# A change to a kernel

A Trainium2 kernel in raw Bass. Each change is traced through the code before it is run; then its result is given, and at the end why.

## The inputs

From the reference program:

~~~python
D_MODEL = 1024
BATCH = 1
SEQ = 256
DEPTH = 1
DEC_BATCH = 1
DEC_SEQ = 64
PAST_LEN = 128
CHUNK = 64
SSM_HEADS = 16
SSM_HEAD_DIM = 64
D_SSM = SSM_HEADS * SSM_HEAD_DIM
SSM_GROUPS = 2
D_STATE = 128
CONV_W = 4
D_CONV = D_SSM + 2 * SSM_GROUPS * D_STATE
SSD_CHUNK = CHUNK
ATT_HEADS = 8
ATT_HEAD_DIM = 64
D_ATT = ATT_HEADS * ATT_HEAD_DIM
LEFT_CHUNKS = 8
ATT_LEFT = LEFT_CHUNKS * CHUNK
BAND = ATT_LEFT + CHUNK
REL_CLIP = 128
ATT_SCALE = ATT_HEAD_DIM ** -0.5
D_MIX = D_SSM + D_ATT
D_IN_PROJ = D_SSM + D_CONV + SSM_HEADS + 3 * D_ATT
N_EXPERTS = 32
TOP_K = 4
D_FF = D_MODEL
SWIGLU_ALPHA = 1.702
SWIGLU_LIMIT = 7.0
MOE_BLOCK = 128
EPS = 1e-5
kernel_name = "hybrid_ssd_chunkattn_moe_stream_step"
_drawn_inputs = setup_inputs
def setup_inputs(seed: int = 0) -> dict:
    key = jax.random.key(seed)
    ks = jax.random.split(key, 25)
    f32 = jnp.float32
    nrm = lambda k, shape, s: jax.random.normal(k, shape, f32) * s
    att_rows = min(ATT_LEFT, PAST_LEN)
    dt0 = jnp.exp(jax.random.uniform(ks[10], (DEPTH, SSM_HEADS), f32, math.log(1e-3), math.log(1e-1)))
    return {
        'x_prompt': nrm(ks[0], (BATCH, SEQ, D_MODEL), 1.0),
        'x_sample': nrm(ks[1], (DEC_BATCH, DEC_SEQ, D_MODEL), 1.0),
        'cache_k': nrm(ks[2], (DEPTH, DEC_BATCH, att_rows, ATT_HEADS, ATT_HEAD_DIM), 1.0),
        'cache_v': nrm(ks[3], (DEPTH, DEC_BATCH, att_rows, ATT_HEADS, ATT_HEAD_DIM), 1.0),
        'state_conv': nrm(ks[4], (DEPTH, DEC_BATCH, CONV_W - 1, D_CONV), 1.0),
        'state_ssm': nrm(ks[5], (DEPTH, DEC_BATCH, SSM_HEADS, SSM_HEAD_DIM, D_STATE), 0.1),
        'norm_mix_g': 1.0 + nrm(ks[6], (DEPTH, D_MODEL), 0.02),
        'w_in': nrm(ks[7], (DEPTH, D_MODEL, D_IN_PROJ), D_MODEL ** -0.5),
        'conv_w': nrm(ks[8], (DEPTH, CONV_W, D_CONV), CONV_W ** -0.5),
        'conv_b': nrm(ks[9], (DEPTH, D_CONV), 0.02),
        'dt_bias': dt0 + jnp.log(-jnp.expm1(-dt0)),
        'a_log': jnp.log(jax.random.uniform(ks[11], (DEPTH, SSM_HEADS), f32, 1.0, 16.0)),
        'd_skip': 1.0 + nrm(ks[12], (DEPTH, SSM_HEADS), 0.1),
        'ssm_norm_g': 1.0 + nrm(ks[13], (DEPTH, D_SSM), 0.02),
        'att_norm_g': 1.0 + nrm(ks[14], (DEPTH, D_ATT), 0.02),
        'rel_bias_table': nrm(ks[15], (DEPTH, ATT_HEADS, 2 * REL_CLIP + 1), 0.1),
        'w_out': nrm(ks[16], (DEPTH, D_MIX, D_MODEL), D_MIX ** -0.5),
        'norm_ffn_g': 1.0 + nrm(ks[17], (DEPTH, D_MODEL), 0.02),
        'w_router': nrm(ks[18], (DEPTH, D_MODEL, N_EXPERTS), D_MODEL ** -0.5),
        'b_router': nrm(ks[19], (DEPTH, N_EXPERTS), 0.01),
        'w_gate_up': nrm(ks[20], (DEPTH, N_EXPERTS, D_MODEL, 2 * D_FF), D_MODEL ** -0.5),
        'b_gate_up': nrm(ks[21], (DEPTH, N_EXPERTS, 2 * D_FF), 0.02),
        'w_down': nrm(ks[22], (DEPTH, N_EXPERTS, D_FF, D_MODEL), D_FF ** -0.5),
        'b_down': nrm(ks[23], (DEPTH, N_EXPERTS, D_MODEL), 0.02),
        'norm_final_g': 1.0 + nrm(ks[24], (D_MODEL,), 0.02),
    }
def setup_inputs(seed=0):
    import zlib
    import numpy as np
    out = dict(_drawn_inputs(seed))
    spreads = {}
    factors = {'b_gate_up': 6.84, 'b_down': 7.736, 'norm_final_g': 2.837}
    for name, (base, spread) in spreads.items():
        noise = np.random.default_rng([zlib.crc32(name.encode()), seed]).standard_normal(out[name].shape)
        drawn = base * np.exp(spread * noise) if base else spread * noise
        out[name] = jnp.asarray(drawn.astype(out[name].dtype))
    for name, factor in factors.items():
        out[name] = (out[name] * factor).astype(out[name].dtype)
    return out
~~~

## The kernel

This version passes the check below. Parts that the changes do not touch are left out, as marked.

~~~python
import numpy as np
import concourse.bass as bass
from concourse import mybir
from contextlib import ExitStack
D = 1024
SP, SS = 256, 64
HEADS, P_HEAD, NSTATE, GROUPS = 16, 64, 128, 2
D_SSM = HEADS * P_HEAD
D_CONV = D_SSM + 2 * GROUPS * NSTATE
TAPS = 4
AH, AD = 8, 64
D_ATT = AH * AD
# ... lines 13 to 16 left out
NE, TOPK, F = 32, 4, 1024
# ... lines 18 to 20 left out
ROWS = [128, 128, 64]
NT = 3
# ... lines 23 to 25 left out
TC = 320
# ... lines 27 to 33 left out
HALF = 512
# ... lines 35 to 44 left out
MAX_BLOCKS = NE + TC * TOPK // CAP
# ... lines 46 to 49 left out
def build(nc, x_prompt, x_sample, cache_k, cache_v, state_conv, state_ssm,
# ... lines 51 to 61 left out
    with ctx:
# ... lines 63 to 68 left out
        r2 = sb("r2", [128, 2584])
# ... lines 70 to 72 left out
        r6 = sb("r6", [128, 4096])
# ... lines 74 to 76 left out
        pg = sb("pg", [128, NE, 2 * NT])
        pcur = sb("pcur", [128, NT])
        gprev = sb("gprev", [128, NT])
        bej = sb("bej", [128, 3])
        before = sb("before", [1, NE], i32)
# ... lines 82 to 93 left out
        place = sb("place", [128, 128 * NT], f32r)
# ... lines 95 to 98 left out
        yy2 = sb("yy2", [128, 2, HALF], f32r)
        def view(region, at, *dims):
            n = int(np.prod(dims))
            v = region[:, at:at + n]
            if len(dims) == 2:
                return v.rearrange("p (a b) -> p a b", b=dims[1])
            if len(dims) == 3:
                return v.rearrange("p (a b c) -> p a b c", b=dims[1], c=dims[2])
            return v
# ... lines 108 to 120 left out
        xn = view(r3, 0, NT, D)
# ... lines 122 to 139 left out
        bias = view(r6, 0, AH, 256)
# ... lines 141 to 167 left out
        gates4 = view(r6, 3584, NT, 4, NE)
# ... lines 169 to 178 left out
        n_few, n_many = view(spare, 18 * NE + 3, 1), view(spare, 18 * NE + 4, 1)
        b_gu = view(r5, 0, 2, D)
# ... lines 181 to 186 stand in the diff
        identb = sb("identb", [128, 128], bf16)
        stack = sb("stack", [128, NE])
# ... lines 189 to 192 left out
        iota = sb("iota", [128, TC + 1])
        rank = iota[:, 1:TC + 1]
# ... lines 195 to 211 left out
        stat = sb("stat", [128, 24])
# ... lines 213 to 219 left out
        PS = ctx.enter_context(nc.psum_tensor("PS", [128, 8, 512], f32))
        table_d = nc.dram_tensor("bias_table_clipped", (AH, 383), f32)
        names = """consts gain_in head_in late_in eps_ready par_mm par_ready cvhist_in ext_out bias_in sraw_in gfin_in ssq xnorm
            hT_mm hT_ready hist_mm hist_ev ck_mm ck_ready sraw_mm sraw_ev proj_mm proj_ev conv_done silu_done dt_mm t2_mm t2_dve
            dtc_ready ln_done cst_ready cst_mm cso_ready cso_out vt_out kt_out key_mm key_ev lane_mm lane_ev dau_ready seg_mm seg_exp gt_mm
            gm_ready ed_ready m_ready xw_ready y_mm y_ev yb_free hst_mm hst_ev sout_out sqrt2 rec2 mixn turn_mm mixS_ready
            qk_mm mx_ready exp_ready pT_mm pT_ready pv_mm o_ready sqrt5 att_mm mixA_ready out_mm out_ev
# ... lines 227 to 233 stand in the diff
        x_in = [sem(f"x_in{t}") for t in range(NT)]
        xres_in = [sem(f"xres_in{t}") for t in range(NT)]
        w_full = [sem(f"w_full{i}") for i in range(SLOTS)]
        block = ctx.enter_context(nc.Block())
        def bank(b, rows=128):
            return PS[0:rows, b, :]
        def bc(ap, *shape):
            return ap.to_broadcast(list(shape))
# ... lines 242 to 248 left out
        def _(sp):
            def load(slot, k, src):
                sp.dma_start(ring[:, slot, :].rearrange("p (k n) -> p k n", k=k), src).then_inc(w_full[slot], 16)
            def wait_used(i):
                if i < 3:
                    sp.wait_ge(s["proj_mm"], 4 * i + 4)
                elif i < 5:
                    sp.wait_ge(s["proj_mm"], 12 + NT * (i - 2))
                elif i < N_IN:
                    sp.wait_ge(s["lane_mm"], (LANE_Q, LANE_K, LANE_V)[i - 5])
                elif i < N_IN + 2:
                    sp.wait_ge(s["out_mm"], SSD_PARTS)
                else:
                    sp.wait_ge(s["out_mm"], OUT_PARTS)
            for t in range(2):
                sp.dma_start(x[:, t, :], x_prompt[0, 128 * t:128 * t + 128, :]).then_inc(x_in[t], 16)
            sp.dma_start(x[0:SS, 2, :], x_sample[0, :, :]).then_inc(x_in[2], 16)
# ... lines 266 to 274 left out
            def load_expert(e, c):
# ... lines 276 to 280 left out
                if c == GU_CHUNKS - 1:
                    slot = ring[:, EXPERT_SLOT[c], :].rearrange("p (k n) -> p k n", k=k)
                    sp.dma_start(slot[:, 0:1, :], rows[:, h, k0:k0 + 1, :]).then_inc(w_full[EXPERT_SLOT[c]], 16)
                    sp.dma_start(slot[:, 1:2, :], rows[:, h, k0 + 1:k0 + 2, :]).then_inc(last_half_full, 16)
                else:
                    load(EXPERT_SLOT[c], k, rows[:, h, k0:k0 + k, :])
            for c in range(GU_CHUNKS + DN_CHUNKS):
# ... lines 288 to 290 left out
                if c == 1:
                    sp.wait_ge(s["ext_out"], 17)
                    sp.wait_ge(s["seg_mm"], 6)
                    sp.wait_ge(s["y_mm"], 5)
                    for q in range(4):
                        sp.dma_start(bias[:, 2 * q:2 * q + 2, :], bass.AP(
                            table_d, head_of(q // 2, 2 * (q % 2)) * 383, [[1, 128], [2 * 383, 2], [1, 256]]))\
                            .then_inc(s["bias_in"], 16)
            sp.wait_ge(s["order_ready"], 1)
            used = ["gs_used", "gs_used1", "gs_used2", "gu_mm", "ds_used", "d_mm"]
            with sp.Fori(1, NE) as n:
                e = sp.value_load(order[0:1, bass.ds(n, 1)], min_val=0, max_val=NE - 1)
                first = sp.value_load(before[0:1, bass.ds(n, 1)], min_val=1, max_val=MAX_BLOCKS)
                for c in range(GU_CHUNKS + DN_CHUNKS):
                    sp.wait_ge(s[used[c]], first)
                    load_expert(e, c)
            for t in range(2):
# ... lines 308 to 315 stand in the diff
            sp.wait_ge(s["sout_out"], 2 * 16)
        @block.gpsimd
        def _(pool):
            g = nc.gpsimd
            npc = [0]
            def step(ins):
                npc[0] += 1
                ins.then_inc(s["pchain"], 1)
                pool.wait_ge(s["pchain"], npc[0])
# ... lines 325 to 342 left out
            g.memset(stat[:, :], 1.0).then_inc(s["consts"], 1)
# ... lines 344 to 368 left out
            def bias_rows(m, arrived):
                for part in PART_ROWS:
                    pool.dma_start(b_gu[part:part + NE, m, :], b_gate_up[0][:, D * m:D * m + D]).then_inc(arrived, 16)
# ... lines 372 to 388 left out
            for m in range(2):
                raw, parts = b_gu[:, m, :], b_gu3[:, D * m:D * m + D]
                pool.wait_ge(s["b_hi"], 2 * m + 1)
                step(g.memset(parts[NE:2 * NE], 0.0))
                for low in PART_ROWS[1:]:
                    step(g.tensor_tensor(raw[low:128], raw[low:128], parts[low:128], ALU.subtract))
                    last = g.tensor_copy(parts[low:128], raw[low:128])
                    if low < PART_ROWS[-1]:
# ... lines 397 to 403 left out
            pool.wait_ge(s["route_ready"], 1)
            g.memset(xb2[0:64, 1, :], 0.0).then_inc(s["zeros_ready"], 1)
# ... lines 406 to 411 stand in the diff
            a = nc.scalar
            ac_n = [0]
            def step(ins):
                ac_n[0] += 1
                ins.then_inc(s["achain"], 1)
                act.wait_ge(s["achain"], ac_n[0])
# ... lines 418 to 421 left out
            for at0, src in ((0, norm_mix_g[0]), (8, norm_ffn_g[0]), (16, ssm_norm_g[0]), (24, att_norm_g[0]), (28, conv_b[0])):
                k = src.shape[0] // 128
                gain(praw[at0:at0 + k, :], src.rearrange("(k p) -> k p", p=128))
# ... lines 425 to 427 left out
            a.activation(stat[:, 11:12], stat[:, 10:11], ACT.Sqrt)
            for t in range(NT):
# ... lines 430 to 432 left out
                a.activation(stat[0:rows, 3 + t:4 + t], stat[0:rows, t:t + 1], ACT.Sqrt,
                             scale=1.0 / D, bias=stat[0:rows, 10:11]).then_inc(s["ssq"], 1)
# ... lines 435 to 450 left out
            for c in range(CT):
                act.wait_ge(s["proj_mm"], c + 1)
                a.activation(pad[:, c, 3:3 + HC], PS[:, c % 4, 0:HC], ACT.Copy).then_inc(s["proj_ev"], 1)
# ... lines 454 to 460 left out
            a.activation(dtt[:, :, :], dtt[:, :, :], ACT.Ln, bias=1.0).then_inc(s["ln_done"], 1)
            for h in range(2):
                for t in range(NT):
                    n = CT + NT * h + t
                    act.wait_ge(s["proj_mm"], n + 1)
                    copy_rows(z, t, slice(512 * h, 512 * h + 512), n % 4, ACT.Silu).then_inc(s["proj_ev"], 1)
# ... lines 467 to 471 left out
            def feature_out(c):
                a.activation(qk[:, c, :], PS[:, lane(), 0:HC], ACT.Copy).then_inc(s["lane_ev"], 1)
            def values_out(t):
                copy_rows(vt, t, slice(0, 512), lane()).then_inc(s["lane_ev"], 1)
            def keys_out(t):
                act.wait_ge(s["key_mm"], t + 1)
                a.activation(kt[0:ROWS[t], t, :], PS[0:ROWS[t], key_bank(t), :], ACT.Copy).then_inc(s["key_ev"], 1)
            def mixed(t, k, b, at):
                return a.activation(mixS[:, k, TCOL[t]:TCOL[t] + ROWS[t]], PS[:, b, at:at + ROWS[t]], ACT.Identity,
                                    scale=gout[:, k:k + 1])
# ... lines 482 to 499 left out
            def norm_ssd(t):
# ... lines 501 to 505 left out
                a.activation(ss, ss, ACT.Sqrt, scale=1.0 / 512, bias=stat[0:rows, 10:11]).then_inc(s["sqrt2"], 1)
            def norm_att(t):
# ... lines 508 to 511 left out
                a.activation(ss, ss, ACT.Sqrt, scale=1.0 / 512, bias=stat[0:rows, 10:11]).then_inc(s["sqrt5"], 1)
# ... lines 513 to 519 left out
            def exponents(i):
# ... lines 521 to 523 left out
                for h in range(4):
                    last = a.activation(sc[0:rows, h, 0:nk], sc[0:rows, h, 0:nk], ACT.Exp,
                                        bias=mx[0:rows, h:h + 1], accum_out=sm[0:rows, h:h + 1])
# ... lines 527 to 562 left out
            for q in range(2):
                a.activation(z[0:SS, 2, 512 * q:512 * q + 512], z[0:SS, 2, 512 * q:512 * q + 512], ACT.Identity,
                             scale=stat[0:SS, 18 + q:19 + q]).then_inc(s["mixn"], 1)
# ... lines 566 to 572 left out
            a.activation(b_gu3[:, 0:D], b_gu[:, 0, :], ACT.Copy).then_inc(s["b_hi"], 1)
            exponents(2)
            act.wait_ge(s["up_in"], 7 * 16)
            a.activation(yy2[:, 0, :], b_dn, ACT.Copy).then_inc(s["b_hi"], 1)
            a.activation(b_gu3[:, D:2 * D], b_gu[:, 1, :], ACT.Copy).then_inc(s["b_hi"], 1)
# ... lines 578 to 586 left out
            def mean_square(t):
# ... lines 588 to 590 left out
                a.activation(stat[0:rows, 3 + t:4 + t], stat[0:rows, t:t + 1], ACT.Sqrt,
                             scale=1.0 / D, bias=stat[0:rows, 10:11]).then_inc(s["sqrt3"], 1)
            def high_parts(t):
                act.wait_ge(s["xn_ready"], t + 1)
                a.activation(xb[t][0:ROWS[t], 0, :], xn[0:ROWS[t], t, :], ACT.Copy).then_inc(s["hi_ready"], 1)
            def middle_parts(t):
                act.wait_ge(s["rest_ready"], t + 1)
                a.activation(middle_part(t), remainder(t), ACT.Copy).then_inc(s["mid_ready"], 1)
# ... lines 599 to 603 left out
            def half_turned(t):
                rows = ROWS[t]
                act.wait_ge(s["hf_mm"], 2 * t + 2)
                a.activation(hfT[t][:, 4:8, :], PS[:, hf_banks(t)[1], :].rearrange("p (k n) -> p k n", k=4)[:, :, 0:rows],
                             ACT.Copy).then_inc(s["hf_act"], 1)
# ... lines 609 to 623 left out
            for free in ("at_ev", "yy_ready"):
                act.sem_inc(s[free], 1)
# ... lines 626 to 638 stand in the diff
                    act.wait_ge(s["kt_out"], NT * 16)
                act.wait_ge(s["at_mm"], b + 1)
                a.activation(at.rearrange("p a b c -> p (a b c)"), bank(4), ACT.Copy).then_inc(s["at_ev"], 1)
                act.wait_ge(s["d_mm"], b + 1)
                a.activation(yy2[:, 0, :], bank(2), ACT.Copy).then_inc(s["yy_ready"], 1)
# ... lines 644 to 646 left out
            act.wait_ge(s["route_ready"], 1)
            total = act.value_load(blocks[0:1, 0:1], min_val=NE, max_val=MAX_BLOCKS)
# ... lines 649 to 660 stand in the diff
            vc = [0]
            def step(ins):
                vc[0] += 1
                ins.then_inc(s["vchain"], 1)
                dve.wait_ge(s["vchain"], vc[0])
            dve.wait_ge(s["consts"], 1)
            v.memset(stat[:, 10:11], EPS).then_inc(s["eps_ready"], 1)
            def normalised(t):
                rows = ROWS[t]
                dve.wait_ge(s["ssq"], t + 1)
                step(v.reciprocal(stat[0:rows, 6 + t:7 + t], stat[0:rows, 3 + t:4 + t]))
                v.tensor_scalar(x[0:rows, t, :], x[0:rows, t, :], stat[0:rows, 6 + t:7 + t], None, ALU.mult)\
# ... lines 673 to 706 left out
            v.tensor_copy(ckT[:, :, :], bank(7).rearrange("p (k n) -> p k n", k=4)).then_inc(s["ck_ready"], 1)
            for q in range(2):
                dve.wait_ge(s["sraw_mm"], q + 1)
                v.tensor_copy(hst_s[:, 512 * q:512 * q + 512], bank(5 + q)).then_inc(s["sraw_ev"], 1)
# ... lines 711 to 778 left out
            def add_part(t, h, b, scale):
                if t < 2:
                    xx = x[:, t, 512 * h:512 * h + 512]
                    last = v.scalar_tensor_tensor(xx, bank(b), scale, xx, ALU.mult, ALU.add)
                else:
                    for q in range(2):
                        xx = x[0:SS, 2, 512 * h + 256 * q:512 * h + 256 * q + 256]
                        part = PS[64 * q:64 * q + SS, b, 0:256]
# ... lines 787 to 796 left out
            for i in range(6):
# ... lines 798 to 813 left out
                if t:
# ... lines 815 to 817 left out
                    v.tensor_tensor(hh, hh, heads(6, 128), ALU.add).then_inc(s["yb_free"], 1)
# ... lines 819 to 823 left out
                v.tensor_tensor(zh, acc[0:rows], zh, ALU.mult).then_inc(s["y_ev"], 1)
# ... lines 825 to 847 left out
            def attended(i):
                t, hg, rows = i // 2, i % 2, ROWS[i // 2]
                dve.wait_ge(s["pv_mm"], i + 1)
                v.tensor_tensor(ot[0:rows, t, 256 * hg:256 * hg + 256].rearrange("p (h b d) -> p b h d", b=2, d=AD),
                                PS[0:rows, 6, 0:256].rearrange("p (b h d) -> p b h d", b=2, d=AD),
                                bc(rs[0:rows, :].rearrange("p (b h) -> p b h", b=2).unsqueeze(3), rows, 2, 2, AD),
                                ALU.mult).then_inc(s["o_ready"], 1)
# ... lines 855 to 863 left out
            v.reciprocal(stat[0:SS, 18:20], stat[0:SS, 18:20]).then_inc(s["rec2"], 1)
# ... lines 865 to 901 left out
            def rest(t):
                dve.wait_ge(s["hi_ready"], t + 1)
                v.tensor_tensor(remainder(t), xn[0:ROWS[t], t, :], xb[t][0:ROWS[t], 0, :], ALU.subtract)\
                    .then_inc(s["rest_ready"], 1)
            def low_parts(t):
                dve.wait_ge(s["mid_ready"], t + 1)
                v.tensor_tensor(low_part(t), remainder(t), middle_part(t), ALU.subtract).then_inc(s["xb_ready"], 1)
# ... lines 909 to 924 left out
            def top_four(t):
# ... lines 926 to 929 left out
                for at0 in range(0, 128, rows):
                    last = v.tensor_reduce(chosen[at0:at0 + rows, t, :], eq[0:rows, t, :, :].rearrange("p k e -> p e k"),
                                           axis=X, op=ALU.add)
                last.then_inc(s["chosen_ready"], 1)
            def positions(t0, t1, found):
                step(v.tensor_tensor(pg[:, :, t0:t1].rearrange("p e t -> p t e"), found.rearrange("p (t e) -> p t e", e=NE),
                                     chosen[:, t0:t1, :], ALU.mult))
# ... lines 937 to 939 left out
            v.tensor_tensor(mixA[:, :, TCOL[2]:TC], PS[:, 1, :].rearrange("p (k n) -> p k n", n=128)[:, :, 0:SS],
                            bc(gout[:, 8:12].unsqueeze(2), 128, 4, SS), ALU.mult).then_inc(s["mixA_ready"], 1)
            rstd(0).then_inc(s["rstd_ready"], 1)
            dve.wait_ge(s["sqrt5"], 3)
# ... lines 944 to 950 stand in the diff
            rstd(1).then_inc(s["rstd_ready"], 1)
            dve.wait_ge(s["rstd_ready"], 1)
# ... lines 953 to 964 left out
            v.tensor_tensor(chosen01, chosen[:, 0, :], chosen[:, 1, :], ALU.add).then_inc(s["chosen01_ready"], 1)
# ... lines 966 to 973 left out
            def positions_of(b, e):
                v.tensor_copy(pcur[:, :], pg[:, bass.ds(e, 1), 0:NT].rearrange("p a n -> p (a n)"))\
                    .then_inc(s["pcur_ready"], 1)
                dve.wait_ge(s["pcur_ready"], b + 1)
            def one_hot(dst, t, j):
                return v.tensor_scalar(dst[:, t, :].rearrange("p (a n) -> p a n", a=2),
                                       bc(rank[:, bass.ds(j * CAP, CAP)].unsqueeze(1), 128, 2, CAP),
# ... lines 981 to 987 left out
            def selector(e):
                v.tensor_copy(sel[:, :], bc(row_of[:, bass.ds(e, 1)], 128, CAP)).then_inc(s["sel_ready"], 1)
            def gathered(b):
                dve.wait_ge(s["xt_mm"], b + 1)
# ... lines 992 to 1004 stand in the diff
            v.tensor_tensor(expo[:, :, :], lg[:, :, :], bc(m8[:, :, 0:1], 128, NT, NE), ALU.subtract).then_inc(s["rexp"], 1)
            count, key, nb = PS[:, 2, 0:NE], key_nb[:, 0, :], key_nb[:, 1, :]
            step(v.tensor_scalar(many, count, float(CAP), None, ALU.is_gt))
            step(v.tensor_scalar(nb, many, 1.0, None, ALU.add))
            for m in range(2, TC // CAP):
                step(v.scalar_tensor_tensor(nb, count, float(CAP * m), nb, ALU.is_gt, ALU.add))
            step(v.tensor_tensor_scan(many_to, many, zeros32, 0.0, ALU.add, ALU.add))
            step(v.tensor_scalar(n_few, many_to[:, NE - 1:NE], -1.0, float(NE + 1), ALU.mult, ALU.add))
            step(v.tensor_scalar(n_many, many_to[:, NE - 1:NE], 1.0, None, ALU.add))
            step(v.tensor_tensor(few, rank[:, 0:NE], many_to, ALU.subtract))
            step(v.tensor_scalar(few, few, n_many, None, ALU.mult))
            step(v.tensor_scalar(key, many_to, n_few, 0.5, ALU.mult, ALU.add))
            step(v.tensor_tensor(key, key, few, ALU.subtract))
            step(v.tensor_tensor(key, key, many, ALU.mult))
            step(v.tensor_tensor(key, key, few, ALU.add))
            step(v.memset(key[:, 0:1], 0.0))
            step(v.tensor_tensor(own, key_nb, bc(ident[:, 0:NE].unsqueeze(1), 128, 2, NE), ALU.mult))
# ... lines 1022 to 1026 left out
            v.tensor_scalar(at_turn[0:NE, 1, :], iota[0:NE, 0:NE + 1], turn_no[0:NE], pidx[0:NE],
                            ALU.is_equal, ALU.mult).then_inc(s["turns_ready"], 1)
# ... lines 1029 to 1038 left out
            step(v.tensor_tensor(done[:, 1, :], done[:, 0, :], by_turn[:, 0, 0:NE], ALU.mult))
            step(v.tensor_tensor(done[:, 2, :], done[:, 0, :], few, ALU.mult))
            step(v.tensor_reduce(bej[:, :], done, axis=X, op=ALU.add))
            v.tensor_tensor(bej[:, 1:2], pidx[:, :], bej[:, 1:2], ALU.subtract).then_inc(s["bej_ready"], 1)
# ... lines 1043 to 1045 left out
            step(v.tensor_tensor(expo[:, :, :], expo[:, :, :], chosen[:, :, :], ALU.mult))
            step(v.tensor_reduce(ps4[:, :], expo[:, :, :], axis=X, op=ALU.add))
            step(v.reciprocal(ps4[:, :], ps4[:, :]))
            dve.wait_ge(s["kt_out"], NT * 16)
            v.tensor_tensor(gates4, bc(expo[:, :, :].unsqueeze(2), 128, NT, 4, NE),
                            bc(ps4[:, :].unsqueeze(2).unsqueeze(3), 128, NT, 4, NE), ALU.mult).then_inc(s["gates_ready"], 1)
            dve.wait_ge(s["bej_mm"], 1)
            step(v.tensor_scalar(turn_of[:, :], PS[0:1, 3, 0:128], float(NE - 1), None, ALU.min))
            step(v.tensor_scalar(place_of[:, :], PS[0:1, 3, 128:256], 0.0, None, ALU.max))
# ... lines 1055 to 1066 stand in the diff
                e_next = dve.value_load(expert_of[0:1, bass.ds(b + 1, 1)], min_val=0, max_val=NE - 1)
                j_next = dve.value_load(place_of[0:1, bass.ds(b + 1, 1)], min_val=0, max_val=TC // CAP - 1)
                if first:
# ... lines 1070 to 1077 stand in the diff
                one_hots(j_next)
                dve.wait_ge(s["gs_used"], b + 1)
                selector(e_next)
                dve.wait_ge(s["gate_mm"], b + 1)
                v.tensor_scalar(ug, bank(0), LIMIT, None, ALU.min).then_inc(s["g_ready"], 1)
                dve.wait_ge(s["sig_ready"], b + 1)
                v.tensor_tensor(sg, sg, ug, ALU.mult).then_inc(s["glu_ready"], 1)
                dve.wait_ge(s["gu_mm"], b + 1)
                v.tensor_scalar(uu, bank(1), LIMIT, -LIMIT, ALU.min, ALU.max).then_inc(s["up_ready"], 1)
# ... lines 1087 to 1096 stand in the diff
                        rest(t)
                dve.wait_ge(s["yy_ready"], b + 2)
                v.tensor_tensor(yy2[:, 1, :], bank(2), yy2[:, 0, :].bitcast(f32), ALU.subtract)\
                    .then_inc(s["yyl_ready"], 1)
            expert_pass(0, 0, first=True)
            for t in range(NT):
                low_parts(t)
            total = dve.value_load(blocks[0:1, 0:1], min_val=NE, max_val=MAX_BLOCKS)
# ... lines 1105 to 1119 stand in the diff
            def tr(out, in_):
                k = in_.shape[0]
# ... lines 1122 to 1133 left out
            def idle_products(b, n):
                for _ in range(n):
                    mm(PS[:, b, 384:512], ident[:, :], ident[:, :], start=True, stop=True)
# ... lines 1137 to 1352 left out
            def scores(i):
# ... lines 1354 to 1356 left out
                for h in range(4):
# ... lines 1358 to 1361 left out
                    at0 = 256 * (h % 2)
# ... lines 1363 to 1441 left out
            def logits(t):
                pe.wait_ge(s["pl_ready"], t + 1)
                mm(PS[0:ROWS[t], lgt_bank(t), 256:256 + NE], lgp[t], stack[:, :], start=True, stop=True).then_inc(s["lgt_mm"], 1)
# ... lines 1445 to 1512 left out
            mm(PS[:, 6, NE:2 * NE], upper[:, :], chosen[:, 1, :], start=False, stop=True).then_inc(s["pos_mm"], 1)
            pe.wait_ge(s["chosen01_ready"], 1)
            mm(PS[:, 5, 0:NE], ones[:, :], chosen01, start=True, stop=False)
            mm(PS[:, 2, 0:NE], ones[:, :], chosen01, start=True, stop=False)
# ... lines 1517 to 1519 left out
            for at0 in (0, SS):
                mm(PS[at0:at0 + SS, 5, 0:NE], upper[0:SS, 0:SS], chosen[0:SS, 2, :], start=False, stop=True)
# ... lines 1522 to 1527 stand in the diff
                                  xn[0:ROWS[t], t, 512 * h:512 * h + 512], start=(t == 0), stop=(t == NT - 1))
                last.then_inc(s["xe_mm"], 1)
# ... lines 1530 to 1535 stand in the diff
                            last = mm(PS[64 * h:64 * h + 64, 3, :], pm[:, t, 64 * h:64 * h + 64],
                                      xb[t][:, part, 512 * h:512 * h + 512], start=(t == 0 and part == 0),
                                      stop=(t == NT - 1 and part == 1))
# ... lines 1539 to 1544 left out
            def places(b):
                if isinstance(b, int):
                    pe.wait_ge(s["p_ready"], 3 * b + 3)
# ... lines 1548 to 1569 stand in the diff
                    last = tr(PS[:, 4, TCOL[t]:TCOL[t] + ROWS[t]], gates4[0:ROWS[t], t, :, :].rearrange("p a e -> p (a e)"))
                last.then_inc(s["gates_mm"], 1)
# ... lines 1572 to 1576 left out
            def expert_pass(b, n, outputs, beside=None):
                pe.wait_ge(s["xt_ev"], b + 1)
                pe.wait_ge(s["sel_ready"], b + 1)
                for m in range(2):
                    for h in range(2):
                        mm(PS[64 * h:64 * h + 64, m, :], sel[:, :], b_gu3[:, D * m + 512 * h:D * m + 512 * h + 512],
                           start=True, stop=False)
                for c in range(GU_CHUNKS):
                    if beside and c == 1:
                        tables_turned()
                    if beside and c == 2:
# ... lines 1588 to 1595 stand in the diff
                        k = 2 * c + kk
                        for h in range(2):
                            last = mm(PS[64 * h:64 * h + 64, m, :], xt[:, k % 4, k // 4, :],
                                      w[:, kk, D * m + 512 * h:D * m + 512 * h + 512],
# ... lines 1600 to 1606 left out
                    else:
                        for kk in range(2):
                            if kk == 1:
# ... lines 1610 to 1616 stand in the diff
                if beside:
                    gather_first(1)
# ... lines 1619 to 1625 left out
                pe.wait_ge(s["c_ready"], b + 2)
# ... lines 1627 to 1629 left out
                for c in range(DN_CHUNKS):
# ... lines 1631 to 1633 left out
                    for kk in range(4):
                        for h in range(2):
                            last = mm(PS[64 * h:64 * h + 64, 2, :], at[:, kk, c, :],
# ... lines 1637 to 1647 left out
            mm(PS[:, 2, 64:66 + 2 * NE], ones[0:NE, :], at_turn[0:NE].rearrange("p a e -> p (a e)"),
               start=True, stop=True).then_inc(s["turns_mm"], 1)
            pe.wait_ge(s["brow_ready"], 2)
            expert_pass(0, 0, outputs=3, beside=True)
            pe.wait_ge(s["zeros_ready"], 1)
# ... lines 1653 to 1660 stand in the diff
    return v[:, :, at:at - n:-1] if at >= n else v[:, :, at::-1]
def every_fourth(v, c):
# ... lines 1663 to 1666 left out
    return (7, 1)[n % 2]
def att_bank(n):
# ... lines 1669 to 1676 stand in the diff
    return (6, 1, 1)[t]
def hf_banks(t):
# ... lines 1679 to 1682 left out
_INS = ['x_prompt', 'x_sample', 'cache_k', 'cache_v', 'state_conv', 'state_ssm',
        'norm_mix_g', 'w_in', 'conv_w', 'conv_b', 'dt_bias', 'a_log', 'd_skip', 'ssm_norm_g',
        'att_norm_g', 'rel_bias_table', 'w_out', 'norm_ffn_g', 'w_router', 'b_router',
        'w_gate_up', 'b_gate_up', 'w_down', 'b_down', 'norm_final_g']
_OUTS = [(1, SP, D), (1, SS, D), (1, 1, SP, AH, AD), (1, 1, SP, AH, AD), (1, 1, TAPS - 1, D_CONV),
         (1, 1, HEADS, P_HEAD, NSTATE), (1, 1, SS, AH, AD), (1, 1, SS, AH, AD), (1, 1, TAPS - 1, D_CONV),
# ... lines 1689 to 1705 left out
~~~

## The check

Each version is built for the chip and then run in the instruction-level simulator with its race detector on. The run must end, and the outputs must be finite and agree with the reference within bounds. A version can fail by a data race, a semaphore race, a deadlock, NaN or inf, wrong values, a read of memory that it has not written, or a refusal by the build. The simulator fills memory that was never written with NaN and refuses most reads of bytes that still belong to an earlier tile.

## Change 1, to the kernel above

~~~diff
--- before.py
+++ after.py
@@ -181,6 +181,7 @@
         b_dn = view(r5, 2048, HALF)
         xrest = view(r2, 1536, D)
         gfin = view(r2, 512, D)
+        gfin_halves = view(r2, 0, HALF)
         lgp = (view(r2, 1024, 128), view(r2, 1152, 128), view(r2, 1280, SS))
         chosen01 = view(r2, 1408, NE)
         ident = sb("ident", [128, 128])
@@ -227,7 +228,7 @@
             sqrt3 rstd_ready xn_ready hf_mm hf_dve hf_act lgp_mm pl_ready lgt_mm chosen_ready chosen01_ready rexp pv_ready pos_mm first_ready zeros_ready route_ready p_ready xe_mm ct_mm xe_ev
             xt_mm xt_ev gu_mm gate_mm gs_used gs_used1 gs_used2 ds_used g_ready sig_ready glu_ready up_ready act_ready
             comb_mm o_ev c_ready at_mm at_ev d_mm yy_ready turns_ready turns_mm order_ready bej_ready bej_mm b_hi brow_ready yyl_ready sel_ready rows_in up_in
-            gates_ready gates_mm hi_ready mid_ready rest_ready xb_ready pcur_ready gates_held sqrt4 fin_ready y_out
+            halves_ready rows_split gates_ready gates_mm hi_ready mid_ready rest_ready xb_ready pcur_ready gates_held sqrt4 fin_ready y_out
             vchain achain pchain""".split()
         s = {n: sem(n) for n in names}
         last_half_full = sem("last_half_full")
@@ -308,8 +309,9 @@
                 sp.wait_ge(s["fin_ready"], t + 1)
                 sp.dma_start(y_prompt[0, 128 * t:128 * t + 128, :], xn[:, t, :]).then_inc(s["y_out"], 16)
             sp.wait_ge(s["fin_ready"], 3)
-            sp.dma_start(y_sample[0, :, :], xn[0:SS, 2, :]).then_inc(s["y_out"], 16)
-            sp.wait_ge(s["y_out"], 48)
+            for h in range(2):
+                sp.dma_start(y_sample[0, :, 512 * h:512 * h + 512], xn[64 * h:64 * h + 64, 2, 0:HALF]).then_inc(s["y_out"], 16)
+            sp.wait_ge(s["y_out"], 4 * 16)
             sp.wait_ge(s["vt_out"], NT * 16)
             sp.wait_ge(s["kt_out"], NT * 16)
             sp.wait_ge(s["cso_out"], 2 * 16)
@@ -406,6 +408,9 @@
             pool.wait_ge(s["vt_out"], NT * 16)
             pool.wait_ge(s["kt_out"], NT * 16)
             pool.wait_ge(s["gates_held"], 1)
+            for h in range(2):
+                pool.dma_start(gfin_halves[64 * h:64 * h + 64], norm_final_g[512 * h:512 * h + 512]
+                               .rearrange("(a n) -> a n", a=1).to_broadcast([64, HALF])).then_inc(s["gfin_in"], 16)
             pool.dma_start(gfin, norm_final_g.rearrange("(a n) -> a n", a=1).to_broadcast([128, D])).then_inc(s["gfin_in"], 16)
         @block.scalar
         def _(act):
@@ -626,13 +631,21 @@
             act.wait_ge(s["xe_mm"], 1)
             a.activation(xe, bank(3), ACT.Copy).then_inc(s["xe_ev"], 1)
             act.wait_ge(s["gates_mm"], 1)
-            a.activation(place[:, 0:TC], PS[:, 4, 0:TC], ACT.Copy).then_inc(s["c_ready"], 1)
+            a.activation(place[:, 0:256], PS[:, 4, 0:256], ACT.Copy)
+            for h in range(2):
+                last = a.activation(place[64 * h:64 * h + 64, 256 + 64 * h:320 + 64 * h], PS[64 * h:64 * h + 64, 4, 256:TC], ACT.Copy)
+            last.then_inc(s["c_ready"], 1)
+            a.activation(x[64:128, 2, 0:HALF], x[0:SS, 2, HALF:D], ACT.Copy).then_inc(s["rows_split"], 1)
             def expert_pass(b):
                 act.wait_ge(s["g_ready"], b + 1)
                 a.activation(sg, ug, ACT.Sigmoid, scale=ALPHA).then_inc(s["sig_ready"], 1)
                 act.wait_ge(s["ct_mm"], b + 1)
-                act.wait_ge(s["comb_mm"], 6 * b + 6)
-                a.activation(place[:, :], PS[:, 5, 0:128 * NT], ACT.Copy).then_inc(s["c_ready"], 1)
+                act.wait_ge(s["comb_mm"], 5 * b + 5)
+                a.activation(place[:, 0:256], PS[:, 5, 0:256], ACT.Copy)
+                for h in range(2):
+                    at0 = 256 + 64 * h
+                    last = a.activation(place[64 * h:64 * h + 64, at0:at0 + 64], PS[64 * h:64 * h + 64, 5, at0:at0 + 64], ACT.Copy)
+                last.then_inc(s["c_ready"], 1)
                 act.wait_ge(s["xe_mm"], b + 2)
                 a.activation(xe, bank(3), ACT.Copy).then_inc(s["xe_ev"], 1)
                 if isinstance(b, int):
@@ -649,12 +662,19 @@
             with act.Fori(1, total) as b:
                 expert_pass(b)
             a.activation(stat[:, 11:12], stat[:, 10:11], ACT.Sqrt)
-            for t in range(NT):
-                act.wait_ge(s["o_ev"], 6 * total + 2 * t + 4)
-                step(a.activation(r6[0:ROWS[t], 0:D], x[0:ROWS[t], t, :], ACT.Square,
-                                  accum_out=stat[0:ROWS[t], t:t + 1]))
-                a.activation(stat[0:ROWS[t], 3 + t:4 + t], stat[0:ROWS[t], t:t + 1], ACT.Sqrt,
-                             scale=1.0 / D, bias=stat[0:ROWS[t], 10:11]).then_inc(s["sqrt4"], 1)
+            for t in range(2):
+                act.wait_ge(s["o_ev"], 5 * total + 2 * t + 4)
+                step(a.activation(r6[:, 0:D], x[:, t, :], ACT.Square, accum_out=stat[:, t:t + 1]))
+                a.activation(stat[:, 3 + t:4 + t], stat[:, t:t + 1], ACT.Sqrt,
+                             scale=1.0 / D, bias=stat[:, 10:11]).then_inc(s["sqrt4"], 1)
+            act.wait_ge(s["o_ev"], 5 * total + 7)
+            step(a.activation(r6[:, 0:HALF], x[:, 2, 0:HALF], ACT.Square, accum_out=stat[:, 2:3]))
+            for h in range(2):
+                other = slice(64 - 64 * h, 128 - 64 * h)
+                last = a.activation(stat[64 * h:64 * h + 64, 12:13], stat[other, 2:3], ACT.Identity,
+                                    scale=1.0 / D, bias=stat[other, 10:11])
+            step(last)
+            a.activation(stat[:, 5:6], stat[:, 2:3], ACT.Sqrt, scale=1.0 / D, bias=stat[:, 12:13]).then_inc(s["sqrt4"], 1)
         @block.vector
         def _(dve):
             v = nc.vector
@@ -944,7 +964,7 @@
             step(v.reciprocal(stat[SS:128, 20:21], stat[0:SS, 20:21]))
             step(v.reciprocal(stat[0:SS, 20:21], stat[0:SS, 20:21]))
             add_att(3)
-            step(v.memset(place[:, TC:128 * NT].bitcast(f32), 0.0))
+            step(v.memset(place[:, 256:128 * NT].bitcast(f32), 0.0))
             step(v.memset(zeros32, 0.0))
             partial_logits(0)
             add_att(4)
@@ -992,13 +1012,13 @@
                 v.tensor_tensor(xt, bank(3).rearrange("p (c h n) -> p c h n", c=4, h=2),
                                 bc(gffn4[:, :, :].rearrange("p h c -> p c h").unsqueeze(3), 128, 4, 2, CAP),
                                 ALU.mult).then_inc(s["xt_ev"], 1)
-            def accumulate(n, t):
-                rows = ROWS[t]
-                for h in range(2):
-                    dve.wait_ge(s["comb_mm"], n + 2 * t + h + 1)
-                    xx = x[0:rows, t, 512 * h:512 * h + 512]
-                    v.scalar_tensor_tensor(xx, PS[0:rows, out_banks(t)[h], :], gprev[0:rows, t:t + 1], xx, ALU.mult, ALU.add)\
-                        .then_inc(s["o_ev"], 1)
+            def accumulate(n, banks):
+                for t in range(NT):
+                    for h in range(2 if t < 2 else 1):
+                        dve.wait_ge(s["comb_mm"], n + 2 * t + h + 1)
+                        xx = x[:, t, 512 * h:512 * h + 512]
+                        v.scalar_tensor_tensor(xx, bank(banks[2 * t + h]), gprev[:, t:t + 1], xx, ALU.mult, ALU.add)\
+                            .then_inc(s["o_ev"], 1)
             positions_of(0, 0)
             first_one_hots(0)
             selector(0)
@@ -1055,12 +1075,16 @@
             v.tensor_copy(expert_of[:, :], PS[0:1, 3, 256:384]).then_inc(s["route_ready"], 1)
             dve.wait_ge(s["gates_ready"], 1)
             step(v.tensor_copy(pg[:, :, NT:2 * NT].rearrange("p e t -> p t e"), gates4[:, :, 0, :]))
+            step(v.tensor_copy(pg[SS:128, :, 2 * NT - 1:2 * NT].rearrange("p e t -> p t e"), gates4[0:SS, 2:3, 0, :]))
             dve.wait_ge(s["route_ready"], 1)
             dve.sem_inc(s["o_ev"], 2)
             dve.wait_ge(s["c_ready"], 1)
             for low in (NE, 3 * NE):
-                v.tensor_tensor(place[low:low + NE, 0:TC], PS[low:low + NE, 4, 0:TC],
-                                place[low:low + NE, 0:TC].bitcast(f32), ALU.subtract).then_inc(s["gates_held"], 1)
+                step(v.tensor_tensor(place[low:low + NE, 0:256], PS[low:low + NE, 4, 0:256],
+                                     place[low:low + NE, 0:256].bitcast(f32), ALU.subtract))
+                own_cols = slice(256, TC) if low == NE else slice(TC, 384)
+                v.tensor_tensor(place[low:low + NE, own_cols], PS[low:low + NE, 4, 256:TC],
+                                place[low:low + NE, own_cols].bitcast(f32), ALU.subtract).then_inc(s["gates_held"], 1)
             dve.wait_ge(s["gates_held"], 2)
             dve.sem_inc(s["yyl_ready"], 1)
             def expert_pass(b, e, first=False):
@@ -1070,8 +1094,12 @@
                     positions_of(1, e_next)
                     first_one_hots(j_next)
                 dve.wait_ge(s["gates_held"], b + 2)
-                accumulate(6 * b, 0)
-                accumulate(6 * b, 1)
+                if first:
+                    dve.wait_ge(s["rows_split"], 1)
+                accumulate(5 * b, OUT_BANKS)
+                dve.wait_ge(s["o_ev"], 5 * b + 7)
+                v.tensor_copy(gprev[:, :], pg[:, bass.ds(e, 1), NT:2 * NT].rearrange("p a n -> p (a n)"))\
+                    .then_inc(s["gates_held"], 1)
                 dve.wait_ge(s["ct_mm"], b + 1)
                 if not first:
                     positions_of(b + 1, e_next)
@@ -1087,10 +1115,6 @@
                 dve.wait_ge(s["glu_ready"], b + 1)
                 dve.wait_ge(s["up_ready"], b + 1)
                 v.scalar_tensor_tensor(ac, uu, 1.0, sg, ALU.add, ALU.mult).then_inc(s["act_ready"], 1)
-                accumulate(6 * b, 2)
-                dve.wait_ge(s["o_ev"], 6 * b + 8)
-                v.tensor_copy(gprev[:, :], pg[:, bass.ds(e, 1), NT:2 * NT].rearrange("p a n -> p (a n)"))\
-                    .then_inc(s["gates_held"], 1)
                 gathered(b + 1)
                 if first:
                     for t in range(NT):
@@ -1105,15 +1129,17 @@
             with dve.Fori(1, total) as b:
                 expert_pass(b, dve.value_load(expert_of[0:1, bass.ds(b, 1)], min_val=0, max_val=NE - 1))
             dve.wait_ge(s["gates_held"], total + 2)
+            accumulate(5 * total, LAST_BANKS)
+            dve.wait_ge(s["gfin_in"], 3 * 16)
             for t in range(NT):
-                accumulate(6 * total, t)
-            dve.wait_ge(s["gfin_in"], 16)
-            for t in range(NT):
-                rows = ROWS[t]
                 dve.wait_ge(s["sqrt4"], t + 1)
-                step(v.reciprocal(stat[0:rows, 6 + t:7 + t], stat[0:rows, 3 + t:4 + t]))
-                v.scalar_tensor_tensor(xn[0:rows, t, :], x[0:rows, t, :], stat[0:rows, 6 + t:7 + t],
-                                       gfin[0:rows], ALU.mult, ALU.mult).then_inc(s["fin_ready"], 1)
+                step(v.reciprocal(stat[:, 6 + t:7 + t], stat[:, 3 + t:4 + t]))
+                if t < 2:
+                    v.scalar_tensor_tensor(xn[:, t, :], x[:, t, :], stat[:, 6 + t:7 + t], gfin, ALU.mult, ALU.mult)\
+                        .then_inc(s["fin_ready"], 1)
+                else:
+                    v.scalar_tensor_tensor(xn[:, t, 0:HALF], x[:, t, 0:HALF], stat[:, 6 + t:7 + t], gfin_halves, ALU.mult, ALU.mult)\
+                        .then_inc(s["fin_ready"], 1)
         @block.tensor
         def _(pe):
             mm = nc.tensor.matmul
@@ -1522,6 +1548,8 @@
             mm(PS[:, 2, 0:NE], ones[0:SS, :], chosen[0:SS, 2, :], start=False, stop=True).then_inc(s["pos_mm"], 1)
             def gather_first(b):
                 pe.wait_ge(s["first_ready"], 3 * b + 3)
+                if b:
+                    pe.wait_ge(s["o_ev"], 5 * b + 2)
                 for t in range(NT):
                     for h in range(2):
                         last = mm(PS[64 * h:64 * h + 64, 3, :], pm32[0:ROWS[t], t, 64 * h:64 * h + 64],
@@ -1530,6 +1558,7 @@
             def gather(b):
                 pe.wait_ge(s["p_ready"], 3 * b + 3)
                 pe.wait_ge(s["xb_ready"], NT)
+                pe.wait_ge(s["o_ev"], 5 * b + 2)
                 for t in range(NT):
                     for part in range(3 if t < 2 else 2):
                         for h in range(2):
@@ -1548,22 +1577,34 @@
                 for t in range(NT):
                     last = mm(PS[:, 5, 128 * t:128 * t + 128], pm[:, t, :], identb[:, :], start=True, stop=True)
                 last.then_inc(s["ct_mm"], 1)
-            def combine(b, t):
-                if t == 0:
-                    if isinstance(b, int):
-                        pe.wait_ge(s["route_ready"], 1)
-                    pe.wait_ge(s["yy_ready"], b + 2)
-                    pe.wait_ge(s["yyl_ready"], b + 2)
-                    pe.wait_ge(s["c_ready"], b + 2)
-                if t != 1:
-                    pe.wait_ge(s["o_ev"], 6 * (b + 1) + t + 2)
+            def spread(t, part, banks):
+                if t == 2:
+                    last = mm(bank(banks[4]), place[:, 256:384], yy2[:, part, :], start=(part == 0), stop=(part == 1))
+                    if part:
+                        last.then_inc(s["comb_mm"], 1)
+                    return
+                for h in range(2):
+                    half = slice(64 * h, 64 * h + 64)
+                    last = mm(bank(banks[2 * t + h]), place[half, 128 * t:128 * t + 128], yy2[half, part, :],
+                              start=(part == 0), stop=(part == 1))
+                    if part:
+                        last.then_inc(s["comb_mm"], 1)
+            def combine(b):
+                if isinstance(b, int):
+                    pe.wait_ge(s["route_ready"], 1)
+                pe.wait_ge(s["yyl_ready"], b + 2)
+                pe.wait_ge(s["c_ready"], b + 2)
+                pe.wait_ge(s["o_ev"], 5 * (b + 1) + 2)
+                for t in range(NT):
+                    for part in range(2):
+                        spread(t, part, OUT_BANKS)
+            def combine_last(b):
+                pe.wait_ge(s["c_ready"], b + 2)
+                pe.wait_ge(s["o_ev"], 5 * (b + 1) + 2)
                 for part in range(2):
-                    for h in range(2):
-                        half = slice(64 * h, 64 * h + 64)
-                        last = mm(PS[:, out_banks(t)[h], :], place[half, 128 * t:128 * t + 128], yy2[half, part, :],
-                                  start=(part == 0), stop=(part == 1))
-                        if part:
-                            last.then_inc(s["comb_mm"], 1)
+                    pe.wait_ge(s[("yy_ready", "yyl_ready")[part]], b + 2)
+                    for t in range(NT):
+                        spread(t, part, LAST_BANKS)
             def gates_turned():
                 pe.wait_ge(s["gates_ready"], 1)
                 for t in range(NT):
@@ -1588,8 +1629,7 @@
                         gates_turned()
                         places(0)
                     if c == outputs:
-                        combine(b - 1, 0)
-                        combine(b - 1, 1)
+                        combine(b - 1)
                     pe.wait_ge(w_full[EXPERT_SLOT[c]], expert_arrival(c) + 16 * n)
                     w = ring[:, EXPERT_SLOT[c], :].rearrange("p (k n) -> p k n", k=2)
                     def gate_up(kk, m):
@@ -1610,7 +1650,6 @@
                                 pe.wait_ge(last_half_full, 16 * n + 16)
                             last = gate_up(kk, 0)
                         last.then_inc(s["gate_mm"], 1)
-                        combine(b - 1, 2)
                         for kk in range(2):
                             last = gate_up(kk, 1)
                         last.then_inc(s["gu_mm"], 1)
@@ -1653,8 +1692,7 @@
             total = pe.value_load(blocks[0:1, 0:1], min_val=NE, max_val=MAX_BLOCKS)
             with pe.Fori(1, total) as b:
                 expert_pass(b, pe.value_load(turn_of[0:1, bass.ds(b, 1)], min_val=0, max_val=NE - 1), outputs=1)
-            for t in range(NT):
-                combine(total - 1, t)
+            combine_last(total - 1)
 def head_of(group, n):
     return 4 * group + 2 * (n % 2) + n // 2
 def backwards(v, at, n):
@@ -1669,8 +1707,8 @@
     return (7, 7, 7, 0, 7, 1)[n]
 def lgt_bank(t):
     return (4, 0, 7)[t]
-def out_banks(t):
-    return ((6, 7), (2, 4), (6, 7))[t]
+OUT_BANKS = (6, 7, 2, 4, 3)
+LAST_BANKS = (6, 7, 0, 1, 3)
 def ssd_bank(n):
     return 0 if n < 2 else 7
 def att_turn_bank(t):
~~~

### Trace

1. The diff, hunk by hunk.
 - `gfin_halves` = r2 columns 0:512.
 - Two semaphores are added, `halves_ready` and `rows_split`.
 - SP stores y_sample as two halves; `y_out` is awaited at 64.
 - Pool loads two halves of the final gain; `gfin_in` reaches 48.
 - ACT writes `place` columns 256:384 as two diagonal blocks, copies sample columns 512:1024 into `x[64:128, 2, 0:HALF]`, counts `comb_mm` by 5 and reworks the last norm.
 - DVE memsets `place` from column 256, accumulates five banks at once, adds gate rows 64:128 to `pg`, splits the gate remainder and moves the `gprev` copy earlier.
 - PE: both gathers wait on `o_ev`; `spread`, `combine` and `combine_last` replace the old combine. OUT_BANKS = 6,7,2,4,3 and LAST_BANKS = 6,7,0,1,3.

2. Is the packed sample product right? `place[:, 256:384]` contracts 128 rows of `yy2`. Rows 0:64 carry output half 0 and rows 64:128 half 1. Blocks (0:64, 256:320) and (64:128, 320:384) are written; the other two must be zero. `step(v.memset(place[:, 256:128 * NT].bitcast(f32), 0.0))` zeroes them, and every later ACT write touches the diagonal only. That memset precedes DVE's `gates_ready`, then PE's `gates_mm`, then ACT's first copy. Output row 64+j then holds token j, columns 512:1024, matching `x[64:128, 2, 0:HALF]`. This closes.

3. Are one-hots for rows 64:128 of t=2 valid? `for at0 in range(0, 128, rows)` duplicates `chosen`, and `for at0 in (0, SS)` duplicates the positions. Columns 320:384 of bank 5 therefore repeat the sample's one-hots. Gate rows are supplied by the copy from `gates4[0:SS, 2:3, 0, :]` into `pg[SS:128, :, 5:6]`, both [64, 1, 32]. The initial fill of `gprev`, including rows 64:128 of column 2, is in lines left out.

4. The gate remainder: rows 32:64 use columns 256:320 and rows 96:128 use 320:384, each against bank 4 columns 256:320. DVE waits `c_ready` 1, so ACT's high parts exist. Two `gates_held` increments remain. Only one operand is in PSUM, which is legal.

5. `x[64:128, 2, 0:HALF]` is written by ACT with `rows_split`, and DVE waits for it before the first accumulate. ACT's input rows were read by ACT in `mean_square`, whose wait is left out. No cycle appears: the copy needs only `gates_mm` and earlier ACT work.

6. Counts. `o_ev` starts at 2 and gains 5 per pass: 7 after pass 0, 12 after pass 1, 5·total+2 after the loop. `accumulate` in pass 0 waits `comb_mm` 1..5, in pass 1 6..10. `gprev` waits 5b+7, which all five meet. `gates_held` is 2, 3, ..., total+2. ACT's last waits 5·total+4, +6, +7 match two, four and five final adds. All agree.

7. Could the early accumulate deadlock? In pass 0 PE combines at c == 3, after `tables_turned` and `gates_turned`; it needs `yyl_ready` 1, `c_ready` 1 and `o_ev` 2, all given before DVE's pass. In later passes it combines at c == 1 on values from the pass before. DVE's accumulate then releases `gather`, which comes later on PE. No cycle is printed.

8. Banks inside the loop. Bank 2: `yyl_ready` b+1 follows both reads of the down product. Bank 4: pass 0's gates are read before `yyl_ready` 1, and later `at` is read before the down product. Bank 3 in pass b: `pe.wait_ge(s["xt_ev"], b + 1)` at the pass start covers DVE's read in `gathered(b)`; in pass 0 `route_ready` covers the tables read from bank 3. The next gather waits `o_ev` 5(b+1)+2, so the accumulate has left bank 3. For pass 0, `gather_first(1)` waits 7. This closes.

9. Banks after the loop. The last pass, b = total-1, still runs `gathered(b + 1)`: DVE waits `xt_mm` total+1, reads `bank(3)` and increments `xt_ev` to total+1. PE's printed `xt_ev` wait in that pass is only for total. Then `combine_last(total - 1)` waits `c_ready` total+1, `o_ev` 5·total+2 and, for part 0, `yy_ready` total+1, and issues `mm(bank(banks[4]), ...)` with banks[4] = 3.

10. Does any of these waits follow DVE's read of bank 3? `o_ev` 5·total+2 is reached by the accumulate, earlier in DVE's program than `gathered(total)`. `c_ready` and `yy_ready` come from ACT. ACT's last needs are `at_mm` and `d_mm` from PE, and its own bank 3 read (`xe`) is ordered, but it waits on nothing DVE does after `act_ready`. `yyl_ready` total+1, issued by DVE after `gathered`, is waited only for part 1. So part 0 of t=2 writes bank 3 with nothing printed ordering it behind DVE's read.

11. Could the read already be covered by an unseen wait? The PE lines around the down product are partly left out; an `xt_ev` wait there would cover it, and the next pass's start is where that wait is printed. The old ending waited `yyl_ready` before any write and used banks 6, 7, 2, 4, so bank 3 was not exposed. The Trainium skill's PSUM page says accesses by two engines to one bank and quadrant must be guarded by semaphore, and that hardware does not arbitrate. In time, sixteen down matmuls probably let DVE finish, but that is not an order.

12. Other LAST_BANKS: banks 0 and 1 were read by DVE before `act_ready`, ahead of the down chain; the PE wait on `act_ready` is left out, but the activations must arrive. Bank 2 is avoided while DVE forms the remainder. Banks 6 and 7 are covered by `o_ev`.

13. The last norm: for the sample, `stat[:, 12:13]` gets the other half's sum over D plus EPS, then Sqrt adds its own. EPS was set on all 128 rows. DVE's final multiply uses `gfin_halves` after `gfin_in` 48, and SP reads after `fin_ready` 3. `r2` columns 0:512 may have another owner in lines left out; nothing printed collides.

14. Ranking: the bank 3 write in `combine_last` part 0 against DVE's read in `gathered(total)` has no printed order on any schedule, so a race report is forecast. The values would still be right, since that last gathered tile is unused. A wait in the unseen PE lines is the main way to a pass.

Verdict before the run: it fails with a data race (chance of passing: 36 in 100).

### Result

The version failed with a data race.

~~~text
PsumBankConflict: PSUM bank conflict (core 0): PE WRITE(PS) and the earlier DVE READ(PS) both use PSUM bank 3, partitions 0-31, and nothing orders them: the earlier instruction is DVE instruction #937 and engine PE is only synchronized with DVE instructions through #936.
Prior Instruction I-1545 : DVE TensorTensor wait:S[xt_mm]>=R[DVE_tmp_1472] out=[dt.float32@r6_set+512:[[4096, 128], [1, 512]]] in=[dt.float32@PS_set+1536:[[4096, 128], [1, 512]], dt.float32@gffn4_set:[[8, 128], [1, 4], [4, 2], [0, 64]]] op=AluOpType.mult  update:S[xt_ev]++1
Current Instruction I-2882 :  PE Matmult out=[dt.float32@PS_set+1536:[[4096, 128], [1, 512]]] in=[dt.float32r@yy2_set:[[1024, 128], [1, 512]], dt.float32r@place_set+256:[[384, 128], [1, 128]]] start_tensor_calc=True stop_tensor_calc=False tile_size=(128, 128) tile_position=(0, 0) 
~~~

## Trying a fix

Steps 9 and 10 found this fault. The earlier read I-1545, DVE instruction #937, is the multiply of `gathered(total)`; the current I-2882 is part 0 of t=2 in `combine_last`, and PE is synchronized only through #936. A repair can make PE await `xt_ev` total+1.

~~~diff
--- before.py
+++ after.py
@@ -1600,4 +1600,5 @@
                         spread(t, part, OUT_BANKS)
             def combine_last(b):
+                pe.wait_ge(s["xt_ev"], b + 2)
                 pe.wait_ge(s["c_ready"], b + 2)
                 pe.wait_ge(s["o_ev"], 5 * (b + 1) + 2)
~~~

With b = total-1 the new wait asks for total+1, exactly the count that the multiply named in the message supplies, and PE has issued the gathered products it needs, so no cycle arises. It also orders earlier DVE reads of banks 0 and 1 before the last writes. Loop counts are untouched. The remaining risk is a fault hidden behind this one in the rewritten last norm, the row-split stores or the values, which seems modest. Chance of passing: 85 in 100.

The patched version passed the check.

The run confirms that the wait for `xt_ev` total+1 removes the reported conflict, and the check found no second fault behind it; the patched version was not run on a chip. The patch cures the fault and keeps the packed product and its bank. It gives up one possible overlap: part 0 into banks 6, 7, 0 and 1 now also waits. A wait just before part 0 of t=2 should serve too, since the message has PE synchronized with every DVE instruction before that read; it was not run.

## Why change 1 failed

The rule that decides the case is the message's, and the Trainium skill's PSUM page agrees: two engines' accesses to one bank and quadrant need a semaphore between them. Before the change, the ending waited for `yyl_ready`, which DVE raises after that read, ahead of every product, and wrote no bank 3. On a chip an actual overlap raises `PSUM_COLLISION`; whether the down products always leave DVE time is not run.

The trace in hindsight. The forecast was right, and steps 9 and 10 decided it. The message settles step 11's doubt: no unseen PE line orders the read. Step 11's sixteen down products recount as 2·4·2, with the two down chunks taken from the names in `used`. Steps 3, 5, 12 and 13 rested partly on left-out lines (the `gprev` fill, a wait in `mean_square`, the `act_ready` wait, owners of `r2`); the patched version keeps all that code and passes, so the simulator found no fault there. The DVE reads of banks 0 and 1 in step 12 were ordered even without the added wait, since they come before #937 and PE was synchronized through #936.

To carry over. When a change moves a wait on another engine later, or lets a product write a bank it did not write before, recheck each bank written ahead of the wait against that engine's last access to it, including a read made only for a next trip that never comes.
